# A change to a kernel

A Trainium2 kernel in raw Bass. Each change is traced through the code before it is run; then its result is given, and at the end why.

## The inputs

From the reference program:

~~~python
D_MODEL = 1024
BATCH = 1
SEQ = 256
DEPTH = 2
N_HEADS = 16
HEAD_DIM = D_MODEL // N_HEADS
N_MIXERS = 2
GRID_W = 64
NA_ROWS = 8
NA_COLS = 16
DIL_GROUPS = ((128, 1), (512, 4), (2048, 16))
N_GROUPS = len(DIL_GROUPS)
BAND_BLOCK = 128
D_FF = -(-8 * D_MODEL // (3 * 256)) * 256
RMS_EPS = 1e-6
NEG_INF = -1e30
N_A_LAYERS = (DEPTH + 1) // 2
N_B_LAYERS = DEPTH // 2
D_MIX = D_MODEL
GROUP_W = D_MIX // 4
HEAD_DIM_2 = 64
GLA_HEADS = GROUP_W // HEAD_DIM_2
GLA_GATE_RANK = 16
GLA_GATE_NORMALIZER = 16.0
GLA_CHUNK = 64
FOX_HEADS = GROUP_W // HEAD_DIM_2
FOX_BLOCK = 128
SSM_HEADS = GROUP_W // HEAD_DIM_2
SSM_HEAD_DIM = HEAD_DIM_2
SSM_GROUPS = 2
SSM_STATE = 128
SSM_CONV = 4
SSM_CHUNK = 128
SSM_XBC = GROUP_W + 2 * SSM_GROUPS * SSM_STATE
SC_GROUPS = 4
SC_CONV = 3
D_FF_2 = 2816
EPS = 1e-6
GLA_COLS = 4 * GROUP_W + GLA_GATE_RANK
FOX_COLS = 3 * GROUP_W + FOX_HEADS
SSM_COLS = GROUP_W + SSM_XBC + SSM_HEADS
SC_COLS = 3 * GROUP_W
_drawn_inputs = setup_inputs
def setup_inputs(seed=0):
    out = dict(first_inputs(seed))
    for name, value in second_inputs(seed + 1).items():
        if name != "x":
            out[name + "_2"] = value
    return out
def setup_inputs(seed=0):
    import zlib
    import numpy as np
    out = dict(_drawn_inputs(seed))
    spreads = {}
    factors = {'norm_ffn_post': 2.782,
     'ffn1_norm_2': 8.0,
     'mix_norm_2': 3.292,
     'gla_b_gate_2': 6.726,
     'gla_norm_2': 28.487,
     'fox_b_forget_2': 14.021,
     'fox_q_norm_2': 8.0,
     'fox_k_norm_2': 8.0,
     'fox_out_norm_2': 53.327,
     'ssm_conv_b_2': 19.191,
     'ssm_D_2': 26.72,
     'ssm_norm_2': 54.885,
     'sc_out_norm_2': 57.078,
     'ffn2_norm_2': 8.0}
    for name, (base, spread) in spreads.items():
        noise = np.random.default_rng([zlib.crc32(name.encode()), seed]).standard_normal(out[name].shape)
        drawn = base * np.exp(spread * noise) if base else spread * noise
        out[name] = jnp.asarray(drawn.astype(out[name].dtype))
    for name, factor in factors.items():
        out[name] = (out[name] * factor).astype(out[name].dtype)
    return out
~~~

## The kernel

This version passes the check below. Parts that the changes do not touch are left out, as marked.

~~~python
from contextlib import ExitStack
import numpy as np
from concourse import mybir
F32 = mybir.dt.float32
FR = mybir.dt.float32r
U32 = mybir.dt.uint32
ALU = mybir.AluOpType
ACT = mybir.ActivationFunctionType
AX = mybir.AxisListType
D = 1024
S = 256
FF = 2816
NF = FF // 128
NK = 8
NH = 16
RAW = 3
RING = 4
# ... lines 18 to 98 left out
    def up(self, *names):
        self.n += self.by
        for name in names:
            self.at[name if isinstance(name, tuple) else (name,)] = self.n
        return self.sem, self.by
    def of(self, *name):
        return self.sem, self.at[name] if self.known else 1
class Line:
    def __init__(self, on):
        self.on = on
        self.passed = {}
    def wait_ge(self, sem, n):
        if self.passed.get(sem.name, 0) < n:
            self.passed[sem.name] = n
            self.on.wait_ge(sem, n)
# ... lines 114 to 121 left out
BASE = [0, 16, 49, 89, 122, 155, 174, 207, 240, 259, 292]
TOK_FIRST = (1, 3, 4)
# ... lines 124 to 126 left out
def build(nc, w_all, x_in, w_gu, cst, dist, prm, post, rpb, out):
    ctx = ExitStack()
    with ctx:
        def sb(name, shape, dt=F32, align=32):
            return ctx.enter_context(nc.sbuf_tensor(name, shape, dt, align_bytes=align))
        def signal(name, by=1):
            return Signal(ctx.enter_context(nc.semaphore(name)), by)
        C = sb("C", [128, NCST])
        PR = sb("PR", [128, NPAR])
        gu = sb("gu", [16, 2, 256])
        ss = sb("ss", [128, 16])
        rr_ = sb("rr", [128, 2])
        rp_ = sb("rp", [128, 2])
# ... lines 140 to 147 stand in the diff
        def arena(specs):
            c = ExitStack()
            made = {}
            with c:
                for name, shape, dt in specs:
                    made[name] = c.enter_context(nc.sbuf_tensor(name, shape, dt))
# ... lines 154 to 157 left out
        AN = arena(att_of("n") + [("nV", [128, 2, D], F32), ("nq", [128, 4, 512], F32),
                                  ("nB", [128, NH * 384], F32), ("nrb", [128, 2, S], F32),
                                  ("ngb", [128, D], F32), ("ntm", [128, 2, D], F32), ("noh", [128, NK, S], FR),
                                  ("nol", [128, NK, S], FR), ("nsmA", [128, 4, 8], F32)])
        AD = arena([("doh", [128, NK, S], FR), ("dol", [128, NK, S], FR)] + att_of("d") +
                   [("dV", [128, 3, 2, D], F32), ("dq", [128, 6, 512], F32),
                    ("dD", [128, 2, 512], F32), ("dB", [128, 4, 1024], F32), ("dsmA", [128, 4, 8], F32)])
        AD["dgb"] = AD["dD"][:, :, :].rearrange("p a b -> p (a b)")
# ... lines 166 to 172 stand in the diff
                    ("hg4", [128, 512], F32)] + att_of("h") +
                   [("hxn", [128, 2, D], F32), ("hqk", [128, 2, 512], F32), ("hvz", [128, 2, 512], F32),
                    ("hvg", [128, 2, 512], F32), ("hka", [128, 2, S], F32), ("hcv", [128, 6, S], F32),
                    ("hd", [128, 6, S], F32), ("hy", [128, 2, 768], F32), ("hg1", [128, 512], F32),
                    ("hg2", [128, 512], F32), ("hg5", [128, 512], F32), ("hSS", [128, 3, 256], F32),
# ... lines 178 to 181 left out
        AH.update(arena([("fce", [128, 6, S], FR), ("fqa", [128, 2, S], FR), ("fg3", [128, 2, S], FR),
                         ("fg4", [128, 2, S], FR)]))
        H = AH
        cvf = H["hcv"][:, :, :].rearrange("p a b -> p (a b)")
        Xs, LS = H["hxn"][:, 0, 512:1024], H["hxn"][:, 1, :]
        Xd, Xe, Bt_, ST = cvf[:, 0:512], cvf[:, 512:768], cvf[:, 768:1024], cvf[:, 1024:1280]
# ... lines 188 to 194 stand in the diff
        s_ident, s_prm, s_cst, s_gu, s_dist = (signal(n, 16) for n in ("s_ident", "s_prm", "s_cst", "s_gu", "s_dist"))
        s_rpb = [signal(f"s_rpb{i}", 16) for i in range(4)]
        s_post = signal("s_post", 16)
        s_out = [[signal(f"s_out{t}{h}", 16) for h in range(2)] for t in range(2)]
        mm, tx, ta, th = (signal(n) for n in ("pe_proj", "pe_turn", "pe_att", "pe_mix"))
        hi, ax, aa, af, ah = (signal(n) for n in ("act_wh", "act_x", "act_att", "act_ffn", "act_mix"))
        lo, vx, va, vf, vh = (signal(n) for n in ("dve_wl", "dve_x", "dve_att", "dve_ffn", "dve_mix"))
# ... lines 202 to 207 left out
        def grp(ap, n):
            return ap.rearrange("p (a b) -> p a b", a=n)
        def pair(ap, n):
            return ap.rearrange("p t (a b) -> p t a b", a=n)
        def flat(ap):
            return ap.rearrange("p a b -> p (a b)")
# ... lines 214 to 221 left out
        rb2 = rb[:, :].unsqueeze(1).broadcast_to([128, 2, S])
# ... lines 223 to 234 left out
            return ap.rearrange("p (j t) -> p t j", t=2)
        def near(ap):
            return ap.rearrange("p (t j) -> p t j", t=2)
        def tile(ap, t):
# ... lines 239 to 251 stand in the diff
        def sp_program(e):
            q = Line(e)
            def fetch(m):
                if m >= RAW:
                    q.wait_ge(*hi.of(m - RAW))
                    q.wait_ge(*lo.of(m - RAW))
                w = width(m)
                q.on.dma_start(raw[m % RAW][:, 0:w], w_all[m, :, 0:w]).then_inc(*s_raw[m % RAW].up(m))
            def gain_row(s, gb):
                if s:
                    q.wait_ge(*mm.of("half", s - 1, 1, 1))
                    q.wait_ge(*vx.of("lo", s, 1, 7))
                    q.wait_ge(*ax.of("sq", s, 1, 1))
# ... lines 265 to 275 left out
            for m in range(RAW, len(PL)):
# ... lines 277 to 285 left out
                if m == BASE[2] + 5:
                    q.wait_ge(*mm.of("half", 1, 1, 1))
                    q.wait_ge(*vx.of("lo", 2, 1, 7))
                    q.wait_ge(*ax.of("sq", 2, 1, 1))
# ... lines 290 to 304 left out
        def pe_program(e):
            t_ = Line(e)
            held = {}
            def claim(b):
                for sig, *name in held.pop(b, ()):
                    t_.wait_ge(*sig.of(*name))
            def mul(o, l, r, start, stop):
                return t_.on.matmul(o, l, r, start=start, stop=stop, skip_group_check=True)
            def turn(s, t, q):
                b = xbank(s, t, q)
                claim(b)
# ... lines 316 to 319 left out
                held[b] = [(vx, "lo", s, t, 4 * q + 3)]
            def factors(s, b=6):
                claim(b)
                t_.wait_ge(*gx.of("r", s))
                for t in range(2):
                    k = mul(P[b][:, toks(t)], rr_[:, t:t + 1].broadcast_to([128, 128]), ident, True, True)
                k.then_inc(*tx.up(("rb", s)))
                held[b] = [(vx, "rb", s)]
            def feat(s, m, b, c0=0, c1=8, between=None):
                n = 2 if PL[m][0] == "P" else 1
                h4 = wh[m % RING][:, 0:n * 1024].rearrange("p (j c n) -> p j c n", j=n, c=NK)
                l4 = wl[m % RING][:, 0:n * 1024].rearrange("p (j c n) -> p j c n", j=n, c=NK)
                if c0 == 0:
                    claim(b)
                t_.wait_ge(*hi.of(m))
                for j in range(n):
                    o = P[b][:, j * S:(j + 1) * S]
                    for c in range(c0, c1):
                        for t in range(2):
                            t_.wait_ge(*ax.of("hi", s, t, c))
                        mul(o, h4[:, j, c, :], xh[:, c, :], c == 0 and j == 0, False)
                        for t in range(2):
                            t_.wait_ge(*vx.of("lo", s, t, c))
                        mul(o, h4[:, j, c, :], xl[:, c, :], False, False)
                    t_.wait_ge(*lo.of(m))
                    for c in range(c0, c1):
                        k = mul(o, l4[:, j, c, :], xh[:, c, :], False, c == NK - 1)
                    if c1 == 8 and j == n - 1:
# ... lines 348 to 360 stand in the diff
                h3 = wh[m % RING][:, :].rearrange("p (c n) -> p c n", c=step)
                l3 = wl[m % RING][:, :].rearrange("p (c n) -> p c n", c=step)
                if m:
                    t_.wait_ge(*hi.of(m))
                for z in ((0, 1) if perm else (t,)):
                    t_.wait_ge(*ax.of("hi", s, z, c))
                xa, xb = ((tile(x[:, c, :], t) if perm else x[:, c, toks(t)]) for x in (xh, xl))
                for hf, b in enumerate(banks):
                    o = P[b][:, :]
                    if c == 0:
                        claim(b)
                    if m == 0:
                        t_.wait_ge(*hi.of(0, i, hf))
                    mul(o, xa, h3[:, i, halfs(hf)], c == 0, False)
                    t_.wait_ge(*(lo.of(0, i, hf) if m == 0 else lo.of(m)))
                    mul(o, xa, l3[:, i, halfs(hf)], False, False)
                    for z in ((0, 1) if perm else (t,)):
                        t_.wait_ge(*vx.of("lo", s, z, c))
                    k = mul(o, xb, h3[:, i, halfs(hf)], False, c == NK - 1)
                if names:
                    k.then_inc(*mm.up(*names))
            def tok(s, m, k0, banks, between=None, perm=False):
                step = 4 // len(banks[0])
                for i in range(step):
                    for t in range(2):
                        block(s, m, i, k0 + i, t, banks[t], [("piece", m)] if t and i == step - 1 else (), perm)
                    if between is not None and i % 2 and k0 + i < NK - 1:
                        between()
            def values_first(s, banks, start=None):
                m = BASE[s]
                for t in range(2):
                    for p in range(3):
                        for i in range(2):
                            block(s, m + p, i, 2 * p + i, t, banks[t], [("piece", m + p)] if t and i else ())
# ... lines 395 to 402 left out
            def gates_first(s):
# ... lines 404 to 406 left out
                def part(p, t):
                    g, c0 = place[p]
                    for i in range(4):
                        names = [("tok", s, g, t)] if p % 2 and i == 3 else []
                        if t and i == 3:
                            names.append(("piece", m + p))
                        block(s, m + p, i, c0 + i, t, (banks[g][t],), names)
                        if t == 0:
                            border(s, 4 * p + i)
                for t in range(2):
                    for p in range(3):
                        part(p, t)
                for t in range(2):
                    part(3, t)
# ... lines 421 to 427 stand in the diff
                        for j in range(2):
                            k = t_.on.transpose(P[b][:, j * S + t * 128:j * S + t * 128 + 128],
                                                AF["fth"][:, t, toks(2 * z + j)], ident)
                    k.then_inc(*tx.up(("th", s, z)))
                    held[b] = [(vf, "tl", s, z)]
            def half(s, m, order, opnd, ready, banks, split, after):
# ... lines 434 to 436 left out
                def rows(i, ts):
# ... lines 438 to 440 left out
                    t_.wait_ge(*hi.of(n))
                    t_.wait_ge(*ready(c)[0])
                    for t in ts:
                        b = banks[2 * hf + t]
                        o = P[b][:, :]
                        if i == first[hf]:
                            claim(b)
                        mul(o, ah_[:, toks(t)], wh[n % RING][:, halfs(i % 4)], i == first[hf], False)
                        t_.wait_ge(*lo.of(n))
                        mul(o, ah_[:, toks(t)], wl[n % RING][:, halfs(i % 4)], False, False)
                        t_.wait_ge(*ready(c)[1])
                        k = mul(o, al_[:, toks(t)], wh[n % RING][:, halfs(i % 4)], False, i == last[hf])
                        done = [("half", s, hf, t)] if i == last[hf] else []
                        if t == 1 and i % 4 == 3:
                            done.append(("piece", n))
                        if done:
                            k.then_inc(*mm.up(*done))
# ... lines 458 to 465 left out
                    for hf in range(2):
                        held[banks[2 * hf + t]] = [(vx, "free", s, hf, t)]
            def ffn(s):
                m = BASE[s]
                if s in TOK_FIRST:
# ... lines 471 to 481 stand in the diff
                    if s in POST:
                        if t == 1 and i == 41:
                            turn(s + 1, 0, 0)
                        if t == 1 and i == 43:
# ... lines 486 to 492 left out
                half(s, m + NF, DOWN, lambda c: (AF["fhh"][:, c, :], AF["fhl"][:, c, :]),
                     lambda c: (af.of("hh", s, c), vf.of("hl", s, c)), (2, 3, 4, 5), 2 if s in POST else 1, after)
            def scores_na(p):
                t_.wait_ge(*va.of("q", 0, p))
                for h in range(2):
                    claim(2 + h)
                for t in range(2):
                    for h in range(2):
                        q = AN["nq"][64 * h:64 * h + 64, p % 4, :]
                        k = mul(P[2 + h][:, t * S:(t + 1) * S], q[:, toks(t)], q[:, S:2 * S], True, True)
# ... lines 503 to 505 left out
            def probs(s, n, pA, banks, place):
                for h in range(2):
                    b = banks[h]
                    claim(b)
# ... lines 510 to 514 left out
            def values_na(p):
                b = 6 + p % 2
                claim(b)
                t_.wait_ge(*aa.of("V", 0, 3))
                for y in range(2):
                    for h in range(2):
                        t_.wait_ge(*aa.of("c", 0, p, h))
                        k = mul(P[b][64 * h:64 * h + 64, 0:S], AN["nV"][:, y, (2 * p + h) * 64:(2 * p + h) * 64 + 64],
# ... lines 523 to 609 left out
            def dil():
                t_.wait_ge(*s_cst.of(0))
                b0 = BASE[2]
# ... lines 613 to 617 left out
                for z in (1, 2):
                    banks = ((6, 7), (3, 5)) if z == 1 else ((0, 1), (2, 4))
                    for m in range(4):
                        tok(2, b0 + 4 * z + m, 2 * m, banks, None, True)
                        if z == 1 and m == 0:
                            claim(0)
                            t_.wait_ge(*vx.of("rb", 2))
# ... lines 625 to 664 left out
            def hybrid(s):
# ... lines 666 to 808 left out
                def gla_state():
                    claim(3)
                    claim(5)
                    t_.wait_ge(*ah.of("ket", s))
                    t_.wait_ge(*ah.of("vg", s, 1))
                    for c in range(3):
                        b, pb, t = (3, 5)[c % 2], 64 * (c % 2), c // 2
                        for f in range(2):
                            col = (c // 2) * 256 + f * 128
                            k = mul(P[b][:, col:col + 128], H["hg1"][pb:pb + 64, t * 256 + f * 128:t * 256 + f * 128 + 128],
# ... lines 819 to 822 left out
                def gla_out():
                    claim(2)
                    t_.wait_ge(*vh.of("at", s, 1))
                    for t in range(2):
                        for h in range(4):
                            f, pr = h // 2, h % 2
                            c = (pr * 4 + f * 2 + t) * 128
                            mul(P[2][:, t * 256 + h * 64:t * 256 + h * 64 + 64], AT[:, c:c + 128],
# ... lines 831 to 833 left out
                    for c in range(1, 4):
                        t, pb = c // 2, 64 * (c % 2)
                        for f in range(2):
                            k = mul(P[2][pb:pb + 64, t * 256 + f * 128:t * 256 + f * 128 + 128],
# ... lines 838 to 840 left out
                def flush(c):
                    b = YBANK[c]
                    claim(b)
                    t_.wait_ge(*vh.of("y", s, c))
                    for t in range(2):
                        for j in range(2):
                            k = t_.on.transpose(P[b][:, j * S + t * 128:j * S + t * 128 + 128],
# ... lines 848 to 854 stand in the diff
                held[2] = [(vh, "hex", s)]
                feat(s, m + 3, 3, 0, 8, extras)
                held[3] = [(vh, "xb", s, 2)]
                tok(s, m + 4, 0, ((4,), (5,)))
                tok(s, m + 5, 4, ((4,), (5,)))
# ... lines 860 to 871 left out
                feat(s, m + 8, 2, 0, 8, lambda: scores(1))
# ... lines 873 to 879 left out
                feat(s, m + 9, 4, 0, 8, second)
# ... lines 881 to 891 left out
                feat(s, m + 12, 1, 0, 8, gla_state)
# ... lines 893 to 898 left out
                def after(i, t):
                    if i == 0:
                        flush(0)
                    if i == 7:
                        claim(7)
                        t_.wait_ge(*ah.of("sq", s))
                        mul(P[7][:, :], cst_("blk", 128), Xd[:, :], True, True).then_inc(*th.up(("blk", s)))
# ... lines 906 to 928 left out
        def act_program(e):
            a = Line(e)
            step = {"at": 0}
            def high(m):
                w, r, k = width(m), m % RAW, m % RING
                a.wait_ge(*s_raw[r].of(m))
                if m >= RING:
                    a.wait_ge(*mm.of("piece", m - RING))
                a.on.activation(wh[k][:, 0:w], raw[r][:, 0:w], ACT.Copy).then_inc(*hi.up((m,)))
            def first_high(i):
                a.wait_ge(*(s_raw[0] if i else s_first).of(0))
                for hf in range(2):
                    n = slice(i * 1024 + hf * 512, i * 1024 + hf * 512 + 512)
                    a.on.activation(wh[0][:, n], raw[0][:, n], ACT.Copy).then_inc(*hi.up((0, i, hf), (0,)))
                step["at"] = 1
            def ahead(m):
                while step["at"] <= min(m + 1, len(PL) - 1):
                    high(step["at"])
                    step["at"] += 1
            def enter(s):
                a.wait_ge(*mm.of("half", s - 1, 1, 1))
                a.wait_ge(*vx.of("lo", s, 1, 7))
                for h in range(2):
                    for t in range(2):
                        a.wait_ge(*ax.of("sq", s, h, t))
            def turn(s, t, q):
# ... lines 955 to 957 left out
                for j in range(4):
                    c = 4 * q + j
                    a.on.activation(xh[:, c, toks(t)], P[b][:, toks(j)], ACT.Identity, bias=0.0,
                                    scale=par(name, l, c)).then_inc(*ax.up(("hi", s, t, c)))
            def squares(s, h, t):
                a.wait_ge(*(s_x[t][h].of(0) if s == 0 else vx.of("x", s - 1, h, t)))
                a.on.activation(SQJ[s][:, t, halfs(h)], xs[:, t, halfs(h)], ACT.Square, bias=0.0, scale=1.0,
                                accum_out=ss[:, 2 * h + t:2 * h + t + 1]).then_inc(*ax.up(("sq", s, h, t)))
# ... lines 966 to 975 left out
            def first_two(s):
                m = BASE[s]
                ahead(m)
                turn(s, 1, 1)
                ahead(m + 1)
                squares(s, 1, 1)
                root(rr_[:, :], nw[:, 0, 0:2], ax, gx.of("v", s), "root", s)
                ahead(m + 2)
            def post_squares(s, h, t, banks):
                a.wait_ge(*mm.of("half", s, h, t))
                a.on.activation(SQJ[s + 1][:, t, halfs(h)], P[banks[2 * h + t]][:, :], ACT.Square, bias=0.0, scale=1.0,
                                accum_out=ss[:, 8 + 2 * h + t:9 + 2 * h + t]).then_inc(*ax.up(("psq", s, h, t)))
            def post_root(s, t):
                root(ss[:, 14 + t:15 + t], nw[:, 1, t:t + 1], ax, vx.of("pv", s, t), "proot", s, t)
            def post_end(s, banks):
                m = BASE[s + 1]
                ahead(m)
                if s not in TOK_FIRST:
# ... lines 994 to 999 left out
                if s not in TOK_FIRST:
# ... lines 1001 to 1015 left out
            def gates_first(s):
# ... lines 1017 to 1019 left out
                enter(s)
                a.wait_ge(*gx.of("r", s))
                for t in range(2):
                    a.wait_ge(*mm.of("tok", s, 0, t))
                    a.on.activation(AF["fg"][:, t, :], P[t][:, :], ACT.Silu, bias=0.0,
# ... lines 1025 to 1031 stand in the diff
            def ffn(s):
                m = BASE[s]
                fs, fg, fh = AF["fs"], AF["fg"], AF["fh"]
                if s in TOK_FIRST:
                    gates_first(s)
                else:
                    first_two(s)
                    enter(s)
                    a.on.preload_act_table_set(SILU)
                for j in range(4 if s in TOK_FIRST else 0, NF):
                    if j:
# ... lines 1043 to 1048 stand in the diff
                    a.on.activation(fs[:, j % 2, :], fg[:, j % 2, 0:S], ACT.Silu).then_inc(*af.up(("s", s, j)))
                    a.wait_ge(*vf.of("h", s, j))
                    a.on.activation(AF["fhh"][:, j, :], fh[:, j % 3, :], ACT.Copy).then_inc(*af.up(("hh", s, j)))
                a.on.preload_act_table_set(LNEXP)
                for p in range(11):
                    ahead(min(m + NF + p + 2, BASE[s + 1] - (1 if s in POST else 0)))
                    if s in POST and p == 5:
                        for t in range(2):
                            post_squares(s, 0, t, (2, 3, 4, 5))
# ... lines 1058 to 1063 left out
            def exp(s, i, pA, sm, rows, scale):
# ... lines 1065 to 1067 left out
                for z, (c0, w) in enumerate(rows):
                    n = a.on.activation(pA[:, c0:c0 + w], pA[:, c0:c0 + w], ACT.Exp, bias=sm[:, i % 4, 2 + z:3 + z],
                                        scale=scale, accum_out=sm[:, i % 4, 4 + z:5 + z])
                n.then_inc(*ah.up(("e", s, i)))
            def turned_probs(s, i, tA, bank, w):
# ... lines 1073 to 1075 left out
                a.on.activation(tA[:, 0:w], P[bank][:, 0:w], ACT.Copy).then_inc(*ah.up(("c", s, i)))
            def exps(s, n, pA, sm, rows, scale):
                for h in range(2):
# ... lines 1079 to 1082 left out
                    for z, (c0, w) in enumerate(rows):
                        k = a.on.activation(pA[h][:, c0:c0 + w], pA[h][:, c0:c0 + w], ACT.Exp, bias=sm[:, q, 2 + z:3 + z],
                                            scale=scale, accum_out=sm[:, q, 4 + z:5 + z])
                    k.then_inc(*aa.up(("e", s, n, h)))
            def both_probs(s, n, tA, banks):
                for h in range(2):
# ... lines 1089 to 1091 left out
                    a.on.activation(tA[h][:, :], P[banks[h]][:, :], ACT.Copy).then_inc(*aa.up(("c", s, n, h)))
            def out_na(p):
                a.wait_ge(*ta.of("o", 0, p))
                a.on.activation(AN["noh"][:, p, :], P[6 + p % 2][:, 0:S], ACT.Copy).then_inc(*ax.up(("oh", 0, p)))
            def out_dil(f):
                a.wait_ge(*ta.of("o", 2, 2 * f + 1))
                a.on.activation(far(AD["doh"][:, f, :]), near(P[6 + f % 2][:, 0:S]), ACT.Copy).then_inc(*ax.up(("oh", 2, f)))
# ... lines 1099 to 1112 left out
            def na():
# ... lines 1114 to 1123 left out
                a.wait_ge(*mm.of("piece", 3))
# ... lines 1125 to 1146 left out
            def dil():
                b0 = BASE[2]
# ... lines 1149 to 1151 left out
                for z in range(3):
# ... lines 1153 to 1159 left out
                    a.wait_ge(*mm.of("piece", b0 + 4 * z + 3))
# ... lines 1161 to 1189 left out
                drain(2, b0 + 36, attend)
            def hybrid(s):
# ... lines 1192 to 1224 left out
                a.on.activation(flat(H["hext"][:, :, :]), P[7][:, 0:48], ACT.Copy).then_inc(*ah.up(("ext", s)))
# ... lines 1226 to 1244 left out
                a.wait_ge(*mm.of("piece", m + 5))
# ... lines 1246 to 1254 left out
                a.on.activation(Xs[:, :], P[1][:, :], ACT.Copy).then_inc(*ah.up(("xs", s)))
                a.wait_ge(*th.of("bt", s))
                a.on.activation(Bt_[:, :], P[2][:, 0:256], ACT.Copy).then_inc(*ah.up(("bt", s)))
# ... lines 1258 to 1277 left out
                a.wait_ge(*mm.of("piece", m + 7))
# ... lines 1279 to 1282 left out
                a.on.activation(ST[:, :], P[4][:, 0:256], ACT.Copy).then_inc(*ah.up(("st", s)))
# ... lines 1284 to 1300 left out
                a.on.activation(g1[:, :], P[1][:, :], ACT.Copy).then_inc(*ah.up(("ket", s)))
                a.wait_ge(*vh.of("o", s, 3))
                a.on.activation(c2, flat(fo), ACT.Square).then_inc(*ah.up(("osq", s)))
# ... lines 1304 to 1306 left out
                a.wait_ge(*mm.of("piece", m + 11))
# ... lines 1308 to 1322 left out
                for f in range(2):
                    for hb in range(2):
                        p0, c0 = 64 * hb, f * 128 + 64 * hb
# ... lines 1326 to 1341 left out
                a.on.activation(Xd[:, :], Xd[:, :], ACT.Exp, bias=0.0, scale=-0.5).then_inc(*ah.up(("sr", s)))
                a.wait_ge(*vh.of("scn", s))
                a.wait_ge(*mm.of("piece", m + 14))
                a.on.activation(YOP[6][0], c2, ACT.Copy).then_inc(*ah.up(("yh", s, 6)))
# ... lines 1346 to 1359 left out
        def dve_program(e):
            v = Line(e)
            step = {"at": 0}
            def low(m):
                w, r, k = width(m), m % RAW, m % RING
                v.wait_ge(*hi.of(m))
                if m >= RING:
                    v.wait_ge(*mm.of("piece", m - RING))
                v.on.tensor_tensor(wl[k][:, 0:w], raw[r][:, 0:w], wh[k][:, 0:w].bitcast(F32),
                                   ALU.subtract).then_inc(*lo.up(m))
            def first_low(i):
                for hf in range(2):
                    n = slice(i * 1024 + hf * 512, i * 1024 + hf * 512 + 512)
                    v.wait_ge(*hi.of(0, i, hf))
                    v.on.tensor_tensor(wl[0][:, n], raw[0][:, n], wh[0][:, n].bitcast(F32),
                                       ALU.subtract).then_inc(*lo.up((0, i, hf), (0,)))
                step["at"] = 1
            def ahead(m):
                while step["at"] <= min(m + 1, len(PL) - 1):
                    low(step["at"])
                    step["at"] += 1
            def enter(s):
                v.wait_ge(*mm.of("half", s - 1, 1, 1))
                v.wait_ge(*ax.of("sq", s, 1, 1))
            def turn(s, t, q):
                b = xbank(s, t, q)
                name, l = GAINS[s]
                v.wait_ge(*ax.of("hi", s, t, 4 * q + 3))
                for j in range(4):
                    c = 4 * q + j
                    v.on.scalar_tensor_tensor(xl[:, c, toks(t)], P[b][:, toks(j)], par(name, l, c),
                                              xh[:, c, toks(t)].bitcast(F32), ALU.mult,
                                              ALU.subtract).then_inc(*vx.up(("lo", s, t, c)))
            def factors(s, b=6):
                v.wait_ge(*tx.of("rb", s))
                v.on.tensor_copy(rb[:, :], P[b][:, 0:256]).then_inc(*vx.up(("rb", s)))
            def first_two(s):
                m = BASE[s]
                ahead(m)
                turn(s, 1, 1)
                ahead(m + 1)
                factors(s)
                ahead(m + 2)
            def add(s, hf, t, banks, scale):
                v.wait_ge(*mm.of("half", s, hf, t))
                v.on.scalar_tensor_tensor(xs[:, t, halfs(hf)], P[banks[2 * hf + t]][:, :], scale, xs[:, t, halfs(hf)],
                                          ALU.mult, ALU.add).then_inc(*vx.up(("x", s, hf, t), ("free", s, hf, t)))
# ... lines 1407 to 1414 left out
            def gained(s, hf, t, gb, tmp, banks):
                v.wait_ge(*s_post.of(s))
                v.wait_ge(*ax.of("psq", s, hf, t))
                v.on.tensor_tensor(tmp[:, t, halfs(hf)], P[banks[2 * hf + t]][:, :], gb[:, halfs(hf)],
                                   ALU.mult).then_inc(*vx.up(("free", s, hf, t)))
            def post_first(s, t, gb, tmp, banks):
                v.wait_ge(*ax.of("psq", s, 0, t))
                v.on.tensor_scalar(ss[:, 12 + t:13 + t], ss[:, 8 + t:9 + t], 1.0 / D, EPS, ALU.mult,
                                   ALU.add).then_inc(*vx.up(("pre", s, t)))
                gained(s, 0, t, gb, tmp, banks)
            def post_tile(s, t, gb, tmp, banks):
                vv, qq, dst = nw[:, 1, t:t + 1], nw[:, 1, 16 + t:17 + t], ss[:, 14 + t:15 + t]
                v.wait_ge(*ax.of("psq", s, 1, t))
                v.wait_ge(*vx.of("pre", s, t))
                v.on.scalar_tensor_tensor(vv, ss[:, 10 + t:11 + t], 1.0 / D, ss[:, 12 + t:13 + t], ALU.mult,
                                          ALU.add).then_inc(*vx.up(("pv", s, t)))
                gained(s, 1, t, gb, tmp, banks)
                v.wait_ge(*ax.of("proot", s, t))
# ... lines 1433 to 1436 left out
                v.on.scalar_tensor_tensor(dst, qq, 1.5, dst, ALU.add, ALU.mult).then_inc(*vx.up(("pr", s, t)))
                v.wait_ge(*vx.of("pr", s, t))
                for q in range(2):
                    v.wait_ge(*vx.of("free", s, q, t))
                    v.on.scalar_tensor_tensor(xs[:, t, halfs(q)], tmp[:, t, halfs(q)], dst, xs[:, t, halfs(q)], ALU.mult,
                                              ALU.add).then_inc(*vx.up(("x", s, q, t)))
            def post_end(s, gb, tmp, banks):
                m = BASE[s + 1]
                ahead(m)
                if s not in TOK_FIRST:
# ... lines 1447 to 1450 left out
                if s not in TOK_FIRST:
# ... lines 1452 to 1457 left out
            def gates_first(s):
# ... lines 1459 to 1461 left out
                ahead(BASE[s] + 4)
                for t in range(2):
                    v.wait_ge(*mm.of("tok", s, 1, t))
                    v.wait_ge(*af.of("ts", s, t))
                    v.on.scalar_tensor_tensor(AF["fth"][:, t, :], P[(2, 4)[t]][:, :], rr_[:, t:t + 1], AF["fg"][:, t, :],
# ... lines 1467 to 1473 stand in the diff
                    k.then_inc(*vf.up(("tl", s, z), ("hl", s, 2 * z), ("hl", s, 2 * z + 1)))
            def ffn(s):
                m = BASE[s]
                j0 = 4 if s in TOK_FIRST else 0
                if s in TOK_FIRST:
                    gates_first(s)
                else:
                    first_two(s)
                    enter(s)
                fs, fg, fh = AF["fs"], AF["fg"], AF["fh"]
                def rest(j):
                    v.wait_ge(*af.of("hh", s, j))
                    v.on.tensor_tensor(AF["fhl"][:, j, :], fh[:, j % 3, :], AF["fhh"][:, j, :].bitcast(F32),
                                       ALU.subtract).then_inc(*vf.up(("hl", s, j)))
                for j in range(j0, NF):
                    if j:
                        ahead(m + j + 1)
                    gj = fg[:, j % 2, :]
                    v.wait_ge(*mm.of("piece", m + j))
# ... lines 1493 to 1499 stand in the diff
                        v.wait_ge(*vf.of("hl", s, j - 3))
                    v.on.tensor_tensor(fh[:, j % 3, :], fs[:, j % 2, :], gj[:, S:2 * S], ALU.mult).then_inc(*vf.up(("h", s, j)))
                    if j > j0:
                        rest(j - 1)
                    if s in TOK_FIRST and j == 5:
                        gates_turn(s)
                rest(NF - 1)
                banks = (2, 3, 4, 5)
                for p in range(11):
                    ahead(min(m + NF + p + 2, BASE[s + 1] - (1 if s in POST else 0)))
# ... lines 1510 to 1522 left out
            def scores(s, i, bank, pA, sm, rows, bias, scale):
# ... lines 1524 to 1528 left out
                for z, (c0, w) in enumerate(rows):
                    n = v.on.tensor_tensor_reduce(pA[:, c0:c0 + w], P[bank][:, c0:c0 + w], bias[z], 1.0, -3e38, ALU.add,
# ... lines 1531 to 1585 left out
            def out_na(p):
                v.wait_ge(*ax.of("oh", 0, p))
                v.on.tensor_tensor(AN["nol"][:, p, :], P[6 + p % 2][:, 0:S], AN["noh"][:, p, :].bitcast(F32),
                                   ALU.subtract).then_inc(*vx.up(("ol", 0, p)))
            def out_dil(f):
                v.wait_ge(*ax.of("oh", 2, f))
# ... lines 1592 to 1599 left out
            def na():
# ... lines 1601 to 1609 left out
                v.wait_ge(*vx.of("rb", 0))
                v.on.tensor_scalar(rq[:, 0, :], rb[:, :], 0.125, None, ALU.mult)
                v.on.tensor_copy(rq[:, 1, :], rb[:, :]).then_inc(*va.up(("rq", 0)))
                for f in range(8):
# ... lines 1614 to 1616 left out
                    v.wait_ge(*mm.of("piece", 4 + f))
# ... lines 1618 to 1635 left out
            def dil():
                b0 = BASE[2]
# ... lines 1638 to 1644 left out
                for f in range(8):
                    for z in range(3):
# ... lines 1647 to 1651 left out
                        v.wait_ge(*mm.of("piece", b0 + 12 + 3 * f + z))
# ... lines 1653 to 1682 left out
                drain(2, b0 + 36, attend, AD["dgb"], AD["dtmp"])
            def hybrid(s):
# ... lines 1685 to 1693 left out
                def feat(dst, b, piece, name):
                    v.wait_ge(*mm.of("piece", piece))
                    v.wait_ge(*vx.of("rb", s))
                    v.on.tensor_tensor(dst, grp(P[b][:, :], 2), rb2, ALU.mult).then_inc(*vh.up(name))
                def conv(f):
                    v.wait_ge(*ah.of("conv", s, f))
                    for k in range(1, 4):
                        v.on.scalar_tensor_tensor(cv[:, f, :], xb[:, f, k:k + S], par("ssm_conv_w_2", l, 6 * k + f),
                                                  cv[:, f, :], ALU.mult, ALU.add).then_inc(*vh.up(("conv", s, f, k)))
# ... lines 1703 to 1719 left out
                def state(c):
# ... lines 1721 to 1724 left out
                    for f in range(2):
                        for hb in range(2):
                            p0, c0 = 64 * hb, f * 128 + 64 * hb
# ... lines 1728 to 1733 left out
                def total(src, n, acc, ready, *name):
                    v.wait_ge(*ready)
                    v.on.tensor_reduce(acc, grp(src, n), AX.X, ALU.add).then_inc(*vh.up(name))
                def short(f):
# ... lines 1738 to 1746 left out
                    for k in range(1, 3):
                        v.on.scalar_tensor_tensor(cvv, hu[:, f, k:k + S], par("sc_conv_w_2", l, 2 * k + f), cvv, ALU.mult,
                                                  ALU.add).then_inc(*vh.up(("s", k, s, f)))
# ... lines 1750 to 1758 left out
                v.wait_ge(*mm.of("piece", m + 2))
                v.on.tensor_tensor(H["hex"][0:24, :], P[2][0:24, 0:S], rb[0:24, :], ALU.mult).then_inc(*vh.up(("hex", s)))
# ... lines 1761 to 1774 left out
                v.on.tensor_tensor(den, P[7][:, 8:12], nacs[:, 0:4], ALU.add).then_inc(*vh.up(("den", s)))
# ... lines 1776 to 1783 left out
                v.on.tensor_tensor(grp(Xe[:, :], 4), grp(Xd[:, 0:256], 4), bc(den, 64), ALU.mult).then_inc(*vh.up(("xe", s)))
# ... lines 1785 to 1818 left out
                v.on.tensor_tensor(Xs, Xs, P[3][:, :], ALU.add).then_inc(*vh.up(("yd", s)))
# ... lines 1820 to 1824 left out
                v.on.tensor_tensor(Xs[:, 256:512], Xs[:, 256:512], Xe[:, :], ALU.add).then_inc(*vh.up(("ys", s)))
# ... lines 1826 to 1854 left out
                for pr in range(2):
                    v.wait_ge(*th.of("at", s, pr))
                    v.on.copy_predicated(grp(AT[:, pr * 512:(pr + 1) * 512], 4), mk,
                                         grp(P[(3, 5)[pr]][:, :], 4)).then_inc(*vh.up(("at", s, pr)))
# ... lines 1859 to 1895 left out
                v.wait_ge(*ah.of("sr", s))
# ... lines 1897 to 1921 left out
        def pool_program(e):
            g = Line(e)
            def root(dst, slot, w, src, n, sig, ready, vname, rname, act):
                vv, qq = nw[:, slot, 0:w], nw[:, slot, 16:16 + w]
                g.wait_ge(*ready)
                g.on.tensor_scalar(vv, src, 1.0 / n, EPS, ALU.mult, ALU.add).then_inc(*sig.up(vname))
# ... lines 1928 to 1932 left out
                g.on.tensor_scalar(qq, qq, -0.5, 1.5, ALU.mult, ALU.add).then_inc(*sig.up(rname + (3,)))
                g.wait_ge(*sig.of(*rname, 3))
                g.on.tensor_tensor(dst, dst, qq, ALU.mult).then_inc(*sig.up(rname))
            def means(s):
                for h in range(2):
                    for t in range(2):
                        g.wait_ge(*ax.of("sq", s, h, t))
                g.on.tensor_tensor(ss[:, 4:6], ss[:, 0:2], ss[:, 2:4], ALU.add).then_inc(*gx.up(("sum", s)))
                root(rr_[:, :], 0, 2, ss[:, 4:6], D, gx, gx.of("sum", s), ("v", s), ("r", s), ax.of("root", s))
            def enter(s):
                g.wait_ge(*mm.of("half", s - 1, 1, 1))
                g.wait_ge(*vx.of("lo", s, 1, 7))
# ... lines 1945 to 1955 left out
            def hybrid(s):
# ... lines 1957 to 1968 left out
                for i in range(2):
                    g.on.tensor_tensor(zb[:, i, :], H["hext"][:, i, 16:24], par("bias8", l, 0, 8),
                                       ALU.add).then_inc(*gh.up(("zb", s, i)))
                g.wait_ge(*ah.of("zl", s))
                for i in range(2):
# ... lines 1974 to 1976 left out
                    g.on.tensor_tensor(nlf[:, i, :], nlf[:, i, :], e16[:, i, 0:4], ALU.add).then_inc(*gh.up(("nlf", s, i)))
                    g.on.tensor_scalar(dtv[:, i, :], zb[:, i, 4:8], 0.0, None, ALU.max).then_inc(*gh.up(("d0", s, i)))
                    g.wait_ge(*gh.of("d0", s, i))
                    g.on.tensor_tensor(dtv[:, i, :], dtv[:, i, :], e16[:, i, 4:8], ALU.add).then_inc(*gh.up(("dt", s, i)))
# ... lines 1981 to 2032 left out
def constants():
# ... lines 2034 to 2036 left out
    def put(name, a):
        c[:, CCOLS[name]:CCOLS[name] + a.shape[1]] = a
# ... lines 2039 to 2044 left out
    put("seg", np.tile((j % 64 != 0).astype(np.float32), (128, 1)))
# ... lines 2046 to 2059 left out
def packed(inputs):
# ... lines 2061 to 2087 left out
    def put(name, l, a):
        prm[:, PCOLS[name, l]:PCOLS[name, l] + a.shape[1]] = a
    for l in range(2):
# ... lines 2091 to 2093 left out
        for name in ("fox_q_norm_2", "fox_k_norm_2"):
            put(name, l, np.tile(inputs[name][l], 2)[:, None])
        for name in ("ssm_conv_w_2", "sc_conv_w_2"):
            put(name, l, inputs[name][l].reshape(-1, 128).T)
        both = np.concatenate([inputs["fox_b_forget_2"][l], inputs["ssm_dt_bias_2"][l]])
        put("bias8", l, np.tile(both, (128, 1)))
        for name in ("ssm_A_log_2", "ssm_D_2"):
            put(name, l, np.tile(inputs[name][l], (128, 1)))
# ... lines 2102 to 2131 left out
~~~

## The check

Each version is built for the chip and then run in the instruction-level simulator with its race detector on. The run must end, and the outputs must be finite and agree with the reference within bounds. A version can fail by a data race, a semaphore race, a deadlock, NaN or inf, wrong values, a read of memory that it has not written, or a refusal by the build. The simulator fills memory that was never written with NaN and refuses most reads of bytes that still belong to an earlier tile.

## Change 1, to the kernel above

~~~diff
--- before.py
+++ after.py
@@ -140,8 +140,8 @@
         nw = sb("nw", [128, 4, 32])
         rb = sb("rb", [128, S])
         xs = sb("xs", [128, 2, D], F32, 1024)
-        xh = sb("xh", [128, NK, S], FR)
-        xl = sb("xl", [128, NK, S], FR)
+        xx = sb("xx", [128, NK, 2, S], FR)
+        xh, xl = xx[:, :, 0, :], xx[:, :, 1, :]
         raw = [sb(f"raw{i}", [128, PW]) for i in range(RAW)]
         wh = [sb(f"wh{i}", [128, PW], FR) for i in range(RING)]
         wl = [sb(f"wl{i}", [128, PW], FR) for i in range(RING)]
@@ -166,7 +166,7 @@
         AD["dtmp"] = AD["dB"][:, 0:2, :]
         AD["dsj"] = AD["dq"][:, 0:4, :].rearrange("p (a b) c -> p a (b c)", a=2)
         AF = arena([("fhh", [128, NF, S], FR), ("fhl", [128, NF, S], FR),
-                    ("fs", [128, 2, S], F32), ("fg", [128, 2, 512], F32), ("fh", [128, 3, S], F32),
+                    ("fs", [128, 2, S], F32), ("ft", [128, 512], F32), ("fg", [128, 2, 512], F32), ("fh", [128, 3, S], F32),
                     ("fgb", [128, D], F32), ("ftm", [128, 2, D], F32), ("fsj", [128, 2, D], F32),
                     ("fth", [128, 2, 512], F32)])
         AH = arena([("hce", [128, 6, S], F32), ("hqa", [128, 2, S], F32), ("hg3", [128, 512], F32),
@@ -188,7 +188,9 @@
         AT = H["hxb"][:, :, :].rearrange("p a b -> p (a b)")[:, 0:1024]
         c2 = H["hqk"][:, 0, :]
         fo = H["hxn"][:, 0, 0:512].rearrange("p (a b) -> p a b", a=2)
-        P = [ctx.enter_context(nc.psum_tensor(f"P{i}", [128, 512], F32)) for i in range(8)]
+        PS = ctx.enter_context(nc.psum_tensor("P", [128, 8 * 512], F32))
+        P = [PS[:, 512 * i:512 * i + 512] for i in range(8)]
+        PZ = PS[:, :].rearrange("p (b z n) -> p b z n", b=8, z=2)
         s_raw = [signal(f"s_raw{i}", 16) for i in range(RAW)]
         s_first = signal("s_first", 16)
         s_x = [[signal(f"s_x{t}{h}", 16) for h in range(2)] for t in range(2)]
@@ -239,13 +241,20 @@
             return far(ap)[:, t, :]
         def xbank(s, t, q):
             return 6 + (q if s <= 4 else t)
-        def fbank(s, j):
-            return (7, 0, 1, 6)[j % 4] if s in TOK_FIRST else (0, 1, 7, 6)[j % 4]
+        def fpair(s, j):
+            b0, b1 = fbanks(s, j)
+            return PZ[:, b0:b1 + 1:b1 - b0, :, :]
+        def fbanks(s, j):
+            if s in TOK_FIRST and j < 6:
+                return {4: (3, 7), 5: (5, 6)}[j]
+            if s not in TOK_FIRST and j < 2:
+                return (((0, 1), (2, 3)) if s == 7 else ((0, 3), (1, 4)))[j]
+            return (0, 1) if (j % 2 == 0) == (s in TOK_FIRST) else (6, 7)
         SQJ = {0: AN["ntm"], 1: AN["nV"], 2: AF["fsj"], 3: AD["dsj"], 5: AF["fsj"], 6: H["hxn"], 8: AF["fsj"],
                9: H["hxn"]}
         SQJ[4] = SQJ[7] = AF["fsj"]
         YOP = {4: (H["fce"][:, 0:2, :], H["fce"][:, 2:4, :]), 2: (H["fce"][:, 4:6, :], H["fqa"][:, :, :]),
-               0: (H["fg3"][:, :, :], H["fg4"][:, :, :]), 6: (xh[:, 6:8, :], xl[:, 6:8, :])}
+               0: (H["fg3"][:, :, :], H["fg4"][:, :, :]), 6: (xx[:, 6, :, :], xx[:, 7, :, :])}
         YOP = {c: tuple(flat(v) for v in vs) for c, vs in YOP.items()}
         NPA, NTA = ([AN[n + str(h)] for h in range(2)] for n in ("npA", "ntA"))
         DPA, DTA = ([AD[n + str(h)] for h in range(2)] for n in ("dpA", "dtA"))
@@ -348,13 +357,32 @@
                         k.then_inc(*mm.up(("piece", m)))
                     if j == 0 and between is not None:
                         between()
-            def first_two(s):
+            def beside(s, m, banks, c0=0, c1=8):
+                h4 = wh[m % RING][:, :].rearrange("p (j c n) -> p j c n", j=2, c=NK)
+                l4 = wl[m % RING][:, :].rearrange("p (j c n) -> p j c n", j=2, c=NK)
+                t_.wait_ge(*hi.of(m))
+                for j, b in enumerate(banks):
+                    if c0 == 0:
+                        claim(b)
+                    for c in range(c0, c1):
+                        for t in range(2):
+                            t_.wait_ge(*ax.of("hi", s, t, c))
+                            t_.wait_ge(*vx.of("lo", s, t, c))
+                        k = mul(P[b][:, :], h4[:, j, c, :], flat(xx[:, c, :, :]), c == 0, False)
+                    if c1 == 8 and j:
+                        k.then_inc(*mm.up(("side", m)))
+                    t_.wait_ge(*lo.of(m))
+                    for c in range(c0, c1):
+                        k = mul(P[b][:, 0:S], l4[:, j, c, :], xh[:, c, :], False, c == NK - 1)
+                if c1 == 8:
+                    k.then_inc(*mm.up(("piece", m)))
+            def first_two(s, put, banks):
                 m = BASE[s]
-                feat(s, m, 0, 0, 4)
+                put(s, m, banks[0], 0, 4)
                 turn(s, 1, 1)
-                feat(s, m + 1, 1, 0, 4)
-                feat(s, m, 0, 4, 8)
-                feat(s, m + 1, 1, 4, 8)
+                put(s, m + 1, banks[1], 0, 4)
+                put(s, m, banks[0], 4, 8)
+                put(s, m + 1, banks[1], 4, 8)
                 factors(s)
             def block(s, m, i, c, t, banks, names=(), perm=False):
                 step = 4 // len(banks)
@@ -421,7 +449,7 @@
                     held[banks[0][t]] = [(af, "ts", s, t)]
                     held[banks[1][t]] = [(vf, "th", s, t)]
             def gates_turn(s):
-                for z, b in ((0, 3), (1, 5)):
+                for z, b in ((0, 2), (1, 4)):
                     claim(b)
                     for t in range(2):
                         t_.wait_ge(*vf.of("th", s, t))
@@ -471,11 +499,12 @@
                     gates_first(s)
                     factors(s)
                 else:
-                    first_two(s)
+                    first_two(s, beside, (fbanks(s, 0), fbanks(s, 1)))
                 for j in range(4 if s in TOK_FIRST else 0, NF):
                     if s in TOK_FIRST or j >= 2:
-                        feat(s, m + j, fbank(s, j))
-                    held[fbank(s, j)] = [(vf, "g", s, j)]
+                        beside(s, m + j, fbanks(s, j))
+                    for b in fbanks(s, j):
+                        held[b] = [(vf, "sum", s, j)]
                     if s in TOK_FIRST and j == 4:
                         gates_turn(s)
                 def after(i, t):
@@ -848,7 +877,7 @@
                                                 H["hy"][:, t, (c + j) * 128:(c + j + 1) * 128], ident)
                     k.then_inc(*th.up(("y", s, c)))
                     held[b] = [(vh, "yl", s, c)]
-                first_two(s)
+                first_two(s, feat, (0, 1))
                 held[0] = [(vh, "xb", s, 0)]
                 held[1] = [(vh, "xb", s, 1)]
                 feat(s, m + 2, 2)
@@ -1025,7 +1054,7 @@
                                     scale=rr_[:, t:t + 1]).then_inc(*af.up(("ts", s, t)))
                     ahead(m + 3 + t)
             def gates_turn(s):
-                for z, b in ((0, 3), (1, 5)):
+                for z, b in ((0, 2), (1, 4)):
                     a.wait_ge(*tx.of("th", s, z))
                     k = a.on.activation(flat(AF["fhh"][:, 2 * z:2 * z + 2, :]), P[b][:, :], ACT.Copy)
                     k.then_inc(*af.up(("hh", s, 2 * z), ("hh", s, 2 * z + 1)))
@@ -1043,6 +1072,10 @@
                         ahead(m + j + 2)
                     if s in TOK_FIRST and j == 5:
                         gates_turn(s)
+                    a.wait_ge(*mm.of("side", m + j))
+                    if j > (4 if s in TOK_FIRST else 0):
+                        a.wait_ge(*vf.of("sum", s, j - 1))
+                    a.on.activation(grp(AF["ft"][:, :], 2), fpair(s, j)[:, :, 1, :], ACT.Copy).then_inc(*af.up(("side", s, j)))
                     a.wait_ge(*vf.of("g", s, j))
                     if j >= (6 if s in TOK_FIRST else 2):
                         a.wait_ge(*vf.of("h", s, j - 2))
@@ -1467,7 +1500,7 @@
                                               ALU.mult, ALU.mult).then_inc(*vf.up(("th", s, t)))
                 factors(s)
             def gates_turn(s):
-                for z, b in ((0, 3), (1, 5)):
+                for z, b in ((0, 2), (1, 4)):
                     v.wait_ge(*af.of("hh", s, 2 * z))
                     k = v.on.tensor_tensor(flat(AF["fhl"][:, 2 * z:2 * z + 2, :]), P[b][:, :],
                                            flat(AF["fhh"][:, 2 * z:2 * z + 2, :]).bitcast(F32), ALU.subtract)
@@ -1493,7 +1526,11 @@
                     v.wait_ge(*vx.of("rb", s))
                     if j >= j0 + 2:
                         v.wait_ge(*vf.of("h", s, j - 2))
-                    v.on.tensor_tensor(grp(gj, 2), grp(P[fbank(s, j)][:, :], 2), rb2, ALU.mult).then_inc(*vf.up(("g", s, j)))
+                    v.wait_ge(*af.of("side", s, j))
+                    v.on.tensor_tensor(grp(gj, 2), fpair(s, j)[:, :, 0, :], grp(AF["ft"][:, :], 2),
+                                       ALU.add).then_inc(*vf.up(("sum", s, j)))
+                    v.wait_ge(*vf.of("sum", s, j))
+                    v.on.tensor_tensor(grp(gj, 2), grp(gj, 2), rb2, ALU.mult).then_inc(*vf.up(("g", s, j)))
                     v.wait_ge(*af.of("s", s, j))
                     if j >= j0 + 3:
                         v.wait_ge(*af.of("hh", s, j - 3))
~~~

### Trace

1. The hunks, in order.
- `xh` and `xl` become views of one tensor `xx` [128, 8, 2, 256].
- `AF` gains `ft` [128, 512] F32.
- Eight PSUM tensors become one `PS`; `P[i]` are slices, `PZ` is a (b z n) view.
- `fbank` becomes `fbanks` (two banks per step) plus `fpair`.
- `YOP[6]` moves to `xx[:, 6]` and `xx[:, 7]`.
- PE gains `beside`, with new name `("side", m)` on `mm`; `first_two` takes `put, banks`.
- `gates_turn` banks move from (3, 5) to (2, 4) on PE, ACT and DVE.
- PE `ffn` calls `beside` and holds both banks on `(vf, "sum", s, j)`.
- `hybrid` calls `first_two(s, feat, (0, 1))`.
- ACT copies `fpair[:, :, 1, :]` into `ft` and raises `("side", s, j)` on `af`.
- DVE adds `fpair[:, :, 0, :]` and `ft` into `gj` (`"sum"`), then scales by `rb2` (`"g"`).

2. Arithmetic of `beside`. Bank b receives wh·xh in columns 0:256 and wh·xl in 256:512, then wl·xh added onto 0:256. At `c == 0`, start clears the bank's bits and writes all 512 columns. Each bank holds one group, so the split 0:4 / 4:8 in `first_two` accumulates intact. The two halves sum to the three products of `feat`. Moving size 512 fills exactly one bank.

3. Operands. `fpair` for (3, 7) slices 3:8:4, giving banks 3 and 7; (0, 3) slices 0:4:3; (1, 4) slices 1:5:3; (6, 7) slices 6:8:1. The largest step is 2048 elements, inside 16 bits. DVE has one PSUM input. `flat(xx[:, c, :, :])` is contiguous. `ft` is written by ACT before DVE reads it. SBUF growth is 2 KiB in one arena; no total can be formed.

4. Does the ACT read after `"side"` meet a PE write in the same bank? PE order for one piece, banks (b0, b1):
- j = 0: eight wide matmuls into b0, then eight `l4` matmuls into `P[b0][:, 0:S]`.
- j = 1: eight wide matmuls into b1, the last carrying `k.then_inc(*mm.up(("side", m)))`.
- Then `t_.wait_ge(*lo.of(m))`, already passed at j = 0, and eight matmuls `mul(P[b][:, 0:S], l4[:, j, c, :], xh[:, c, :], ...)` into b1, the last carrying `("piece", m)`.

ACT's waits are `a.wait_ge(*mm.of("side", m + j))` and `vf "sum" j - 1`. It then reads columns 256:512 of b0 and b1 on all 128 partitions.

5. Numbers for s = 1 (m = 16). Step j = 4: banks (3, 7), piece 20. `"side"` fires with bank 3 finished and bank 7 still due eight matmuls on columns 0:256. This first trip skips the `"sum"` wait. ACT reads bank 7 columns 256:512 with nothing ordering it against those eight writes. Step j = 6: banks (0, 1), collision in bank 1. Step j = 7: banks (6, 7), bank 7. Last step j = 21, piece 37: banks (6, 7) again. The Trainium skill, "PSUM — Partial Sum Buffer", states that two engines on one bank and quadrant at once raise a collision even at disjoint columns, and that guarding goes by bank, not address.

6. Does an earlier ACT wait cover piece m + j? `high(n)` waits on `("piece", n - RING)`. `ahead(m + j + 2)` issues `high` up to m + j + 3, which waits on piece m + j − 1 only. The wait on `vf "sum" j - 1` follows piece m + j − 1 as well. At j = 5, `gates_turn` waits on `tx "th"`, which PE issues after piece m + 4 and before piece m + 5. The wait on `vf "g"`, which would imply piece m + j, comes after the copy. Except at j = 1 of the `first_two` path, where `"sum"` 0 follows `factors` and so piece m + 1, no printed wait closes the overlap, and it stands on every other step of every `ffn`.

7. DVE against PE and ACT. The add follows `mm "piece" m + j` and `af "side"`, so both banks are quiet when DVE reads. PE reuse waits on `"sum"` through `held` and `claim`. ACT overwrites `ft` only after `"sum" j - 1`. The write to `gj` follows `vf "h" j - 2`, which itself followed `af "s" j - 2`. The in-place multiply waits on its own `"sum"`. These accesses are ordered.

8. First writes to `gj` in the token-first path. `gates_first` uses `AF["fg"][:, t, :]`; DVE reads it for `"th"`, and at j = 4 the add overwrites `fg[:, 0]` on the same engine. The add waits on `af "side"`, which the printed lines do not tie to `"th"` completion for t = 0. Lines 404 to 406 with the PE banks are left out. DVE and ACT show banks 0, 1 for the gates and 2, 4 for the second product, so `gates_turn` claiming 2 and 4 waits on `(vf, "th", s, t)` and is ordered by `held`.

9. Is there a wait cycle? For s = 1: PE runs piece 20 (banks 3, 7), `gates_turn`, piece 21 (banks 5, 6; bank 6 held on `vx "rb"`), piece 22 (banks 0, 1, held on `af "ts"`), piece 23 (bank 6 held on sum 5, bank 7 on sum 4). ACT at j = 5 issues `high(24)`, needing piece 20, then side 21. ACT at j = 6 issues `high(25)`, needing piece 21. DVE at j waits on piece m + j and side j, both reachable: ACT's side j needs sum j − 1, h j − 1 and, through PE's `"side"`, `low(m + j)`, all issued earlier by DVE. In the other path `first_two` raises side m, piece m, side m + 1, piece m + 1 in rising order; `turn` and `factors` use banks 6, 7, apart from (0, 3), (1, 4) or (0, 1), (2, 3). Every wait points backward, so the chain advances.

10. `YOP[6]`. `flat` merges contiguous bytes here, which `xx[:, 6]` and `xx[:, 7]` give. They cover the same chunks 6 and 7 of hi and lo as before, and the writer waits on `("piece", m + 14)`. The readers stand in lines left out.

11. Semaphore counts. `"side"` adds one increment on `mm` attached to a matmul; the Trainium skill, "TensorE: Matmul & The Clock Gate", states that matmuls end in program order, so each count names one instruction.

12. Weighing. Values, written memory and wait order hold. The one fault found is the ACT copy out of bank b1 released by `"side"` while PE still writes columns 0:256 of that bank. It is unordered on every schedule and first arises at s = 1, j = 4, bank 7. The bytes are disjoint, so a check by address alone would let it through, but a bank conflict counts as a race here. The forecast is failure by a data race on a PSUM bank.

Verdict before the run: it fails with a data race (chance of passing: 17 in 100).

### Result

The version failed with a data race.

~~~text
PsumBankConflict: PSUM bank conflict (core 0): Activation READ(P) and the earlier PE WRITE(P) both use PSUM bank 7, partitions 0-31, and nothing orders them: the earlier instruction is PE instruction #880 and engine Activation is only synchronized with PE instructions through #872.
Prior Instruction I-7946 :  PE Matmult out=[dt.float32@P_set+3584:[[4096, 128], [1, 256]]] in=[dt.float32r@xx_set+3584:[[4096, 128], [1, 256]], dt.float32r@wl0_set+1920:[[2048, 128], [1, 128]]] start_tensor_calc=False stop_tensor_calc=True tile_size=(128, 128) tile_position=(0, 0)  update:S[pe_proj]++1
Current Instruction I-1224 : ACT Activation wait:S[pe_proj]>=26 out=[dt.float32@ft_set:[[512, 128], [1, 512]]] in=[dt.float32@P_set+1792:[[4096, 128], [2048, 2], [1, 256]], 0, 1, 0] func=ActivationFunctionType.Copy  update:S[act_ffn]++1
~~~

## Trying a fix

Steps 4 and 5 found this: PE #880, writing `P`+3584 (bank 7, columns 0:256), is the eighth matmul after #872, which raises `"side"`. ACT's `pe_proj` >= 26 covers only #872. The copy needs `("piece", m + j)`, raised once both banks are finished.

~~~diff
--- before.py
+++ after.py
@@ -370,6 +370,4 @@
                             t_.wait_ge(*vx.of("lo", s, t, c))
                         k = mul(P[b][:, :], h4[:, j, c, :], flat(xx[:, c, :, :]), c == 0, False)
-                    if c1 == 8 and j:
-                        k.then_inc(*mm.up(("side", m)))
                     t_.wait_ge(*lo.of(m))
                     for c in range(c0, c1):
@@ -1073,5 +1071,5 @@
                     if s in TOK_FIRST and j == 5:
                         gates_turn(s)
-                    a.wait_ge(*mm.of("side", m + j))
+                    a.wait_ge(*mm.of("piece", m + j))
                     if j > (4 if s in TOK_FIRST else 0):
                         a.wait_ge(*vf.of("sum", s, j - 1))
~~~

The piece increment sits on the last matmul into either bank, so the copy follows every write, in every `ffn`. No cycle arises: DVE issues `low(m + j)` at least two steps before it needs ACT's copy, so PE can finish the piece. Dropping the `"side"` increment shifts `mm` counts consistently, since each wait looks its count up. A fault in the later `beside` calls of `first_two`, not reached before, remains possible. Chance of passing: 83 in 100.

The patched version passed the check.

The run confirms that the copy on `("piece", m + j)` is ordered, and the check finds no further fault; the patched version was not run on a chip. The patch cures the fault and gives up ScalarE's overlap with the last eight matmuls (four at piece m where `first_two` splits it, none at piece m + 1, where the copy already waited on `"sum"` 0); the read of bank b0 waits for b1's last matmul too. The forecast's "at least two steps before" is false for j = j0 and j0 + 1: their `low` calls come before the loop, with no step and one step between; both still come before the add that needs the copy.

## Why change 1 failed

The rule comes from the Trainium skill, "PSUM — Partial Sum Buffer": two engines on one bank and quadrant at once collide even at disjoint columns, with an error status and wrong reads. On a chip the early read could return wrong data when the two overlap (not run). Before the change, VectorE read the bank only after `mm.of("piece", m + j)`.

The trace in hindsight. Steps 4 to 6 decided it, and they hold for the pair reported: they placed `"side"` before eight writes to the second bank, named the bank and columns, and found no other wait that closes the gap. Step 4's counts need a limit: where `first_two` splits a piece into chunks 0:4 and 4:8, the matmuls come in fours, and four, not eight, follow `"side"`.

The message does not print s, but it bears out step 5's s = 1: it reads `wl0`, and of the pieces that use banks (3, 7), which are 20, 93 and 126, only piece 20 has `m % RING` equal to 0. Steps 8, 9 and 10 rested on left-out lines. Step 8 left open the VectorE read of `fg` for `"th"` against the add that overwrites `fg[:, 0]`; the first run stopped before testing it, and the patched version, which keeps those lines, passed. The first result bears out step 12: the checker reports this PSUM pair of two engines by bank and partitions, not by address. It also shows that the build accepted step 3's strided operands.

To carry over. When a change lets ScalarE or VectorE access part of a PSUM bank on an earlier matmul increment, list the matmuls issued after that increment and check that none writes the same bank and quadrant, whatever the columns, unless it is ordered before that access by another wait, or after it.
